# A change to a kernel

A Trainium2 kernel in Tile. Each change is traced through the code before it is run; then its result is given, and at the end why.

## The inputs

From the reference program:

~~~python
D_MODEL = 1024
BATCH = 1
SEQ = 512
DEPTH = 1
CHUNK = 64
N_MIXERS = 3
N_LAYERS_A = len(range(0, DEPTH, N_MIXERS))
N_LAYERS_B = len(range(1, DEPTH, N_MIXERS))
N_LAYERS_C = len(range(2, DEPTH, N_MIXERS))
RMS_EPS = 1e-6
D_FF = 4 * D_MODEL
CONV_W = 4
GDN_DK = 128
GDN_DV = 128
GDN_HEADS = D_MODEL // GDN_DK
GDN_QK = GDN_HEADS * GDN_DK
GDN_V = GDN_HEADS * GDN_DV
GDN_CONV_CH = 2 * GDN_QK + GDN_V
GDN_IN = GDN_CONV_CH + GDN_V + 2 * GDN_HEADS
S5_GROUP = 16
S5_GROUPS = D_MODEL // S5_GROUP
S5_STATE = 64
M2_INNER = 2 * D_MODEL
M2_HEAD_DIM = 64
M2_HEADS = M2_INNER // M2_HEAD_DIM
M2_GROUPS = 8
M2_HPG = M2_HEADS // M2_GROUPS
M2_STATE = 128
M2_BC = M2_GROUPS * M2_STATE
M2_CONV_CH = M2_INNER + 2 * M2_BC
M2_IN = M2_INNER + M2_CONV_CH + M2_HEADS
HEAD_DIM = 64
CONV_HEADS = 4
ATTN_HEADS = 8
SGU_HEADS = 4
CONV_W_2 = CONV_HEADS * HEAD_DIM
ATTN_W = ATTN_HEADS * HEAD_DIM
SGU_W = SGU_HEADS * HEAD_DIM
D_MIX = CONV_W_2 + ATTN_W + SGU_W
CONV_WIDTH = 3
def setup_inputs(seed=0):
    out = dict(first_inputs(seed))
    for name, value in second_inputs(seed + 1).items():
        if name != "x":
            out[name + "_2"] = value
    return out
def setup_inputs(seed=0):
    import zlib
    import numpy as np
    out = dict(_drawn_inputs(seed))
    spreads = {}
    factors = {'norm_mlp_g': 2.73,
     'gdn_o_norm_g': 3.709,
     'q_norm_g_2': 5.472,
     'k_norm_g_2': 7.43,
     'sgu_norm_g_2': 6.456,
     'sgu_b_2': 4.743,
     'norm3_g_2': 35.703}
    for name, (base, spread) in spreads.items():
        noise = np.random.default_rng([zlib.crc32(name.encode()), seed]).standard_normal(out[name].shape)
        drawn = base * np.exp(spread * noise) if base else spread * noise
        out[name] = __import__('jax').numpy.asarray(drawn.astype(out[name].dtype))
    for name, factor in factors.items():
        out[name] = (out[name] * factor).astype(out[name].dtype)
    return out
~~~

## The kernel

This version passes the check below. Parts that the changes do not touch are left out, as marked.

~~~python
from contextlib import ExitStack
import concourse.bass as bass
import concourse.tile as tile
from concourse import mybir
from concourse._compat import with_exitstack
F32 = mybir.dt.float32
R = mybir.dt.float32r
BF16 = mybir.dt.bfloat16
AF = mybir.ActivationFunctionType
ALU = mybir.AluOpType
MUL, ADD, SUB, MAX, MIN = ALU.mult, ALU.add, ALU.subtract, ALU.max, ALU.min
P = 128
T = 512
KD = 8
NH = 8
NC = 4
STEP = 655
MM = 213
TR = 107
US = 6
UM = 5
UK = 3
WR = 2
PACE = 2800
OD = 4500
RD = 2000
HD = 4500
GD = 5500
R0 = 2500
R1 = 7500
RO = 4000
PL = 5
SQ = 2500
OQ = 8000
LAG = 2
MD = 1800
MS = 4000
_SP = [
# ... lines 39 to 45 left out
NSP = _n
class Mix:
    def __init__(self):
        self.now = 0
        self.sides = []
        self.filler = None
    def add(self, gen, delay=0):
        self.sides.append([self.now + delay, len(self.sides), gen])
    def _step(self, s):
        try:
            cost, delay = next(s[2])
        except StopIteration:
            self.sides.remove(s)
            return
        self.now += cost
        s[0] = self.now + delay
    def tick(self, cost):
        self.now += cost
        while self.sides:
            s = min(self.sides, key=lambda s: s[0])
            if s[0] > self.now:
                return
            self._step(s)
    def wait(self):
        s = min(self.sides, key=lambda s: s[0])
        if s[0] > self.now + 200 and self.filler is not None:
            cost = next(self.filler, None)
            if cost is not None:
                self.now += cost
                return
            self.filler = None
        self.now = max(self.now, s[0])
        self._step(s)
    def drain(self):
        while self.sides:
            self.wait()
class Big:
    def __init__(self, pool, name, dt):
        self.pool, self.name, self.dt, self.t = pool, name, dt, [None, None]
    def half(self, i):
        if self.t[i] is None:
            self.t[i] = self.pool.tile([P, 4, T], self.dt, tag="b", name=self.name)
        return self.t[i]
    def __getitem__(self, k):
        return self.half(k // 4)[:, k % 4]
    def chunks(self, k):
        return self[k].rearrange("p (c i) -> p c i", c=NC)
    def group(self, hg, c):
        return self.half(hg)[:, :, c * P:(c + 1) * P]
@with_exitstack
def tile_gdn_then_mix(ctx: ExitStack, tc: tile.TileContext, A: dict, out: bass.AP):
# ... lines 97 to 99 left out
    cst = ctx.enter_context(tc.tile_pool(name="cst", bufs=1))
    wp = ctx.enter_context(tc.tile_pool(name="wp", bufs=2))
    bp = ctx.enter_context(tc.tile_pool(name="bp", bufs=17))
    kp = ctx.enter_context(tc.tile_pool(name="kp", bufs=3))
    up = ctx.enter_context(tc.tile_pool(name="up", bufs=4))
    sp = ctx.enter_context(tc.tile_pool(name="sp", bufs=2))
    psm = ctx.enter_context(tc.tile_pool(name="psm", bufs=2, space=bass.MemoryType.PSUM))
    psg = ctx.enter_context(tc.tile_pool(name="psg", bufs=6, space=bass.MemoryType.PSUM))
    dr = ctx.enter_context(tc.tile_pool(name="dr", bufs=1, space=bass.MemoryType.DRAM))
    mix = Mix()
    def big(name, dt=F32):
        return Big(bp, name, dt)
    def k4(name, dt=F32, shape=(P, 2 * T)):
        return kp.tile(list(shape), dt, tag="k4", name=name)
    def um(name, shape=(P, T)):
        return up.tile(list(shape), F32, tag="um", name=name, bufs=UM)
    def us(name, shape=(P, T)):
        return up.tile(list(shape), F32, tag="us", name=name, bufs=US)
    def uk(name, shape=(P, T)):
        return up.tile(list(shape), F32, tag="uk", name=name, bufs=UK)
    def st(name, shape):
        return sp.tile(list(shape), F32, tag=name, name=name)
    def pmm(shape=(P, T), name="mm"):
        return psm.tile(list(shape), F32, tag="mm", name=name)
    def pg(shape=(P, 4, P), name="pg"):
        return psg.tile(list(shape), F32, tag="g", name=name)
    def f(ap):
        return ap.bitcast(F32)
    def split(src, H, L, scale=1.0, eng=v, pin=False):
        i = s.activation(out=H, in_=src, func=AF.Copy, scale=scale)
        if pin:
            tc.keep_in_program_order(i)
        if isinstance(scale, float):
            eng.tensor_tensor(out=L, in0=src, in1=f(H), op=SUB)
        else:
            v.scalar_tensor_tensor(out=L, in0=src, scalar=scale, in1=f(H), op0=MUL, op1=SUB)
    stores = []
    def wunit(ap, eng=v):
        n = ap.shape[1]
        raw = wp.tile([P, 1024], F32, tag="wr", name="wr", bufs=WR)
        nc.sync.dma_start(out=raw[:, :n], in_=ap)
        while stores:
            nc.sync.dma_start(**stores.pop(0))
        H = wp.tile([P, 1024], R, tag="wh", name="wh")
        L = wp.tile([P, 1024], R, tag="wl", name="wl")
        s.copy(H[:, :n], raw[:, :n])
        eng.tensor_tensor(out=L[:, :n], in0=raw[:, :n], in1=f(H[:, :n]), op=SUB)
        return H, L
    def mm3(ps, wH, wL, xH, xL, first, last):
        pe.matmul(ps, lhsT=wH, rhs=xH, start=first, stop=False)
        pe.matmul(ps, lhsT=wH, rhs=xL, start=False, stop=False)
        pe.matmul(ps, lhsT=wL, rhs=xH, start=False, stop=last)
    def proj(w_ap, xH, xL, order=range(KD), eng=v, ps=None):
        H, L = w_ap if isinstance(w_ap, tuple) else wunit(w_ap, eng)
        ps = pmm() if ps is None else ps
        for i, k in enumerate(order):
            o = slice(k * P, (k + 1) * P)
            mm3(ps, H[:, o], L[:, o], xH[k], xL[k], i == 0, i == KD - 1)
            if i < KD - 1:
                mix.tick(STEP)
        mix.now += STEP
        return ps
    def rsqrt(alloc, m, shape, pin=False):
        y0 = alloc("rs_y", shape)
        ln = s.activation(out=y0, in_=m, func=AF.Ln)
        if pin:
            tc.keep_in_program_order(ln)
        s.activation(out=y0, in_=y0, func=AF.Exp, scale=-0.5)
        t = alloc("rs_t", shape)
        v.tensor_tensor(out=t, in0=y0, in1=y0, op=MUL)
        v.scalar_tensor_tensor(out=t, in0=t, scalar=-0.5, in1=m, op0=MUL, op1=MUL)
        v.scalar_tensor_tensor(out=t, in0=t, scalar=1.5, in1=y0, op0=ADD, op1=MUL)
        return t
    def table(name):
        tc.keep_in_program_order(nc.scalar.preload_act_table_set(name))
    def sq_acc(acc, src, first, scale=1.0, eng=g, pin=False):
        t = acc if first else um("sq")
        i = s.activation(out=t, in_=src, func=AF.Square, scale=scale)
        if pin:
            tc.keep_in_program_order(i)
        if not first:
            eng.tensor_tensor(out=acc, in0=acc, in1=t, op=ADD)
    def row_sums(acc):
        ps = pg((P, NC), "prow")
        for c in range(NC):
            pe.matmul(ps[:, c:c + 1], lhsT=acc[:, c * P:(c + 1) * P], rhs=ones[:, 0:1], start=True, stop=True)
        return ps
    def mean_eps(acc):
        m = st("mn", (P, NC))
        v.tensor_scalar(out=m, in0=row_sums(acc), scalar1=1.0 / 1024, scalar2=1e-6, op0=MUL, op1=ADD)
        return m
    def spread(col):
        ps = pg((P, T), "pspread")
        for c in range(NC):
            pe.matmul(ps[:, c * P:(c + 1) * P], lhsT=col[:, c:c + 1].to_broadcast([P, P]), rhs=ident, start=True, stop=True)
        return ps
    def row_form(ps, lhs, rhs):
        for c in range(NC):
            pe.matmul(ps[32 * c:32 * c + 32], lhsT=lhs(c), rhs=rhs(c), start=True, stop=True)
        return ps
    def mean_rows(acc):
        m = us("m", (P, P))
        ps = row_form(pg((P, P), "prow"), lambda c: ones, lambda c: acc[:, c * P:(c + 1) * P])
        v.tensor_scalar(out=m, in0=ps, scalar1=1.0 / 1024, scalar2=1e-6, op0=MUL, op1=ADD)
        return m
    def over_rows(dst, t, name):
        d = dr.tile([NC, P], F32, name=name)
        nc.sync.dma_start(out=d, in_=t[0:P:32])
        over(dst.rearrange("p (c i) -> p c i", c=NC), d)
    def store(ps, n, name):
        t = sp.tile([n, P], F32, tag="row", name="row", bufs=1)
        s.copy(t, ps)
        d = dr.tile([n, P], F32, name=name)
        nc.sync.dma_start(out=d, in_=t)
        return d
    def over(dst, d):
        n = dst.shape[0]
        nc.sync.dma_start(out=dst, in_=d.unsqueeze(0).to_broadcast([n] + list(d.shape)))
    ones = cst.tile([P, 32], F32, name="ones")
    ident = cst.tile([P, P], F32, name="ident")
    tri = cst.tile([P, P], F32, name="tri")
    prm = cst.tile([P, NSP], F32, name="prm")
    v.memset(ones, 1.0)
    table("natural_log_exp_and_others")
    def par(name, j=0, n=1):
        o, _ = _OFF[name]
        return prm[:, o + j:o + j + n]
    def raw_half(raw, ap, i):
        nc.sync.dma_start(out=raw[:, 512 * i:512 * i + 512], in_=ap[:, 512 * i:512 * i + 512])
    x = big("x")
    cs = A["cst"]
    w0 = [[wp.tile([P, 1024], dt, tag=tag, name=tag, bufs=n) for dt, tag, n in ((F32, "wr", WR), (R, "wh", 2), (R, "wl", 2))] for _ in range(2)]
    wab = us("wab", (P, KD, 32))
    def load_x(k):
        nc.sync.dma_start(out=x[k], in_=A["xT"][:, k])
    def load_w(w, i):
        o = slice(512 * i, 512 * i + 512)
        nc.sync.dma_start(out=w0[w][0][:, o], in_=A["wqkv"][(8, 0)[w]][:, o])
# ... lines 238 to 248 left out
    for k in (5, 6, 7):
        load_x(k)
    nc.sync.dma_start(out=ident, in_=cs[0])
    nc.sync.dma_start(out=tri, in_=cs[1])
    xH, xL = big("xH", R), big("xL", R)
    pab, pk0, pq0, pss = pg((P, T), "pab0"), pg((P, T), "mm"), pg((P, T), "mm"), pg((P, T), "pss0")
    sq = [(um if k < 4 else us)("sq") for k in range(KD)]
    def first(k, w):
        o = slice(k * P, (k + 1) * P)
        mm3((pk0, pq0)[w], w0[w][1][:, o], w0[w][2][:, o], xH[k], xL[k], k == 0, k == KD - 1)
    def first_ab(half):
        for j in range(4):
            k = 4 * half + j
            pe.matmul(pab[32 * j:32 * j + 32], lhsT=wab[:, k], rhs=x[k], start=half == 0, stop=half == 1)
    def first_sq(half):
        for j in range(4):
            pe.matmul(pss[32 * j:32 * j + 32], lhsT=ones, rhs=sq[4 * half + j], start=half == 0, stop=half == 1)
    def square(k):
        if k in (1, 3, 5):
            i = v.tensor_tensor(out=sq[k], in0=x[k], in1=x[k], op=MUL)
        else:
            i = s.activation(out=sq[k], in_=x[k], func=AF.Square)
        tc.keep_in_program_order(i)
    def split_w(w, i):
        o = slice(512 * i, 512 * i + 512)
        r_, H, L = w0[w]
        split(r_[:, o], H[:, o], L[:, o], pin=True)
    for k in range(KD):
        if k in (0, 4):
            split_w(0, k // 4)
        split(x[k], xH[k], xL[k], par("g1", k), pin=True)
        if k in (0, 4):
            split_w(1, k // 4)
# ... lines 282 to 292 left out
    ab, ssr = uk("ab"), uk("ssr")
    s.copy(ssr, pss)
    s.copy(ab, pab)
    sel = cst.tile([P, 32], F32, name="sel")
    v.tensor_reduce(out=sel, in_=ident.rearrange("p (j m) -> p m j", j=4), op=ADD, axis=mybir.AxisListType.X)
    first(4, 1)
    pm = pg((P, NC), "prow")
    for c in range(NC):
        pe.matmul(pm[:, c:c + 1], lhsT=ssr[:, c * P:(c + 1) * P], rhs=sel[:, 0:1], start=True, stop=True)
    m1 = st("mn", (P, NC))
    v.tensor_scalar(out=m1, in0=pm, scalar1=1.0 / 1024, scalar2=1e-6, op0=MUL, op1=ADD)
    r1 = cst.tile([P, NC], F32, name="r1")
    r1B = uk("r1B")
    v.tensor_copy(r1, rsqrt(st, m1, (P, NC)))
    pa = row_form(pg((P, P), "pab"), lambda c: sel, lambda c: ab[:, c * P:(c + 1) * P])
    abr = us("abr", (P, P))
    s.copy(abr, pa)
    first(5, 1)
    first(6, 1)
    s.copy(r1B, spread(r1))
    first(7, 1)
    cw = cst.tile([P, 24, 4], F32, name="cw")
    g.tensor_scalar(out=cw.rearrange("p a b -> p (a b)"), in0=par("conv", 0, 96), scalar1=0.5, scalar2=None, op0=MUL)
    goh = cst.tile([P, 1], F32, name="goh")
    g.tensor_scalar(out=goh, in0=par("go"), scalar1=0.5, scalar2=None, op0=MUL)
    gt = cst.tile([P, NC, NH], F32, name="gt")
    beta = cst.tile([P, NC, NH], F32, name="beta")
    ngt = cst.tile([P, NC, NH], F32, name="ngt")
    ea = cst.tile([P, NH], F32, name="ea")
    s.activation(out=ea, in_=par("alog", 0, NH), func=AF.Exp)
    gate_rows = []
    def gates():
        pt = pg((P, NC, 32), "pab")
        pe.transpose(pt.rearrange("p c m -> p (c m)"), abr, ident)
        a0, a1 = st("a0", (P, NC, NH)), st("a1", (P, NC, NH))
        ptr = us("ptr", (P, NC, 16))
        v.tensor_tensor(out=ptr, in0=pt[:, :, 0:16], in1=r1.unsqueeze(2).to_broadcast([P, NC, 16]), op=MUL)
        v.tensor_tensor(out=a0, in0=ptr[:, :, 0:NH], in1=par("dtb", 0, NH).unsqueeze(1).to_broadcast([P, NC, NH]), op=ADD)
        s.activation(out=beta, in_=ptr[:, :, NH:2 * NH], func=AF.Exp, scale=-1.0)
        s.activation(out=a1, in_=a0, func=AF.Abs)
        s.activation(out=a1, in_=a1, func=AF.Exp, scale=-1.0)
        s.activation(out=a1, in_=a1, func=AF.Ln, bias=1.0)
        v.scalar_tensor_tensor(out=a0, in0=a0, scalar=0.0, in1=a1, op0=MAX, op1=ADD)
        v.tensor_scalar(out=a0, in0=a0, scalar1=-1.0, scalar2=None, op0=MUL)
        v.tensor_tensor(out=gt, in0=a0, in1=ea.unsqueeze(1).to_broadcast([P, NC, NH]), op=MUL)
        v.tensor_scalar(out=beta, in0=beta, scalar1=1.0, scalar2=None, op0=ADD)
        v.reciprocal(out=beta, in_=beta)
        yield 100, GD
        pn = pg((P, NC, NH), "pn")
        pc = pg((NC * NH, P), "pc")
        pe.matmul(pc, lhsT=gt.rearrange("p c h -> p (c h)"), rhs=tri, start=True, stop=True)
        gate_rows.append(store(pc, NC * NH, "cum_d").rearrange("(c h) i -> h c i", h=NH))
        pe.matmul(pn, lhsT=tri, rhs=gt.rearrange("p c h -> p (c h)"), start=True, stop=True)
        v.tensor_scalar(out=ngt, in0=pn, scalar1=-1.0, scalar2=None, op0=MUL)
    kg, qg, kd, QK, N = big("kg"), big("qg"), big("kd"), big("QK"), big("N")
    Nd = bp.tile([P, 32, 32], F32, tag="b", name="Nd")
    ssk = cst.tile([P, NH, NC], F32, name="ssk")
    ssq = cst.tile([P, NH, NC], F32, name="ssq")
    sj = cst.tile([P, NH, NC], F32, name="sj")
    cd = cst.tile([P, NH, NC], F32, name="cd")
    def conv_silu(ps, m, dst=None):
        t = um("t")
        v.tensor_tensor(out=t, in0=ps, in1=r1B, op=MUL)
        u = um("u")
        s.activation(out=u, in_=t, func=AF.Copy, scale=cw[:, m, 3:4])
        for d in (1, 2, 3):
            v.scalar_tensor_tensor(out=u[:, d:], in0=t[:, :T - d], scalar=cw[:, m, 3 - d:4 - d], in1=u[:, d:], op0=MUL, op1=ADD)
        th = t
        s.activation(out=th, in_=u, func=AF.Tanh)
        u4 = u.rearrange("p (c i) -> p c i", c=NC)
        v.scalar_tensor_tensor(out=u4 if dst is None else dst, in0=th.rearrange("p (c i) -> p c i", c=NC), scalar=1.0,
                               in1=u4, op0=ADD, op1=MUL)
        return u4
    def head(h, kq):
        eg = us("eg", (P, NC, P))
        over(eg, gate_rows[0][h])
        yield 0, HD
        E = us("E", (P, NC, P))
        g.affine_select(out=E, in_=eg, pattern=[[0, NC], [1, P]], compare_op=ALU.is_ge, fill=-1e30, base=0, channel_multiplier=-1)
        s.activation(out=eg, in_=eg, func=AF.Exp)
        for c in range(NC):
            s.activation(out=E[:, c], in_=E[:, c], func=AF.Exp, bias=ngt[:, c, h:h + 1])
        g.tensor_copy(cd[:, h], eg[:, :, P - 1])
        yield 0, 200
        pk = pg(name="pk")
        for c in range(NC):
            pe.transpose(pk[:, c], kq[:, c, 0], ident)
        for c in range(NC):
            s.activation(out=st("jk", (P, P)), in_=pk[:, c], func=AF.Square, accum_out=ssk[:, h, c:c + 1])
        for c in range(NC):
            s.activation(out=kd.chunks(h)[:, c], in_=pk[:, c], func=AF.Copy, scale=E[:, c, P - 1:P])
        rk = st("rk", (P, NC))
        v.tensor_scalar(out=rk, in0=ssk[:, h], scalar1=1e-6, scalar2=None, op0=ADD)
        v.reciprocal(out=rk, in_=rk)
        v.tensor_tensor(out=sj[:, h], in0=rk, in1=beta[:, :, h], op=MUL)
        v.tensor_tensor(out=kg.chunks(h), in0=kq[:, :, 0], in1=eg, op=MUL)
        yield 4 * TR, 300
        pq = pg(name="pq")
        for c in range(NC):
            pe.transpose(pq[:, c], kq[:, c, 1], ident)
        for c in range(NC):
            s.activation(out=st("jk", (P, P)), in_=pq[:, c], func=AF.Square, accum_out=ssq[:, h, c:c + 1])
        v.tensor_tensor(out=qg.chunks(h), in0=kq[:, :, 1], in1=eg, op=MUL)
        yield 4 * TR, 300
        for half in range(2):
            pM = pg((P, 2, 2, P), "pM")
            for cc in range(2):
                c = 2 * half + cc
                pe.matmul(pM[:, cc], lhsT=kq[:, c, 0], rhs=kq[:, c], start=True, stop=True)
            for cc in range(2):
                c = 2 * half + cc
                v.scalar_tensor_tensor(out=N.chunks(h)[:, c], in0=pM[:, cc, 0], scalar=sj[:, h, c:c + 1], in1=E[:, c], op0=MUL, op1=MUL)
            v.tensor_tensor(out=QK.chunks(h)[:, 2 * half:2 * half + 2], in0=pM[:, :, 1], in1=E[:, 2 * half:2 * half + 2], op=MUL)
            if not half:
                yield 4 * MM, 300
        if h % 4 == 3:
            Nh = N.half(h // 4).rearrange("p h (c i) -> p (h c) i", c=NC)
            for b in range(4):
                q = slice(32 * b, 32 * b + 32)
                (s.copy if h == 7 else g.tensor_copy)(Nd[q, 4 * h - 12:4 * h + 4], Nh[q, :, q])
        yield 4 * MM, 0
    kq = k4("kq", shape=(P, NC, 2, P))
    mix.add(gates(), 0)
    mix.tick(0)
    conv_silu(pk0, 8, kq[:, :, 0])
    conv_silu(pq0, 0, kq[:, :, 1])
    mix.add(head(0, kq), 6500)
    for h in range(1, NH):
        kq = k4("kq", shape=(P, NC, 2, P))
        conv_silu(proj(A["wqkv"][8 + h], xH, xL), 8 + h, kq[:, :, 0])
        mix.tick(0)
        conv_silu(proj(A["wqkv"][h], xH, xL), h, kq[:, :, 1])
        mix.tick(0)
        mix.add(head(h, kq), 0)
        mix.tick(0)
    G_d = dr.tile([NH, P, T], F32, name="G_d")
    def gate(h):
        ps = proj(A["wgate"][h], xH, xL)
        z = um("z")
        v.tensor_tensor(out=z, in0=ps, in1=r1B, op=MUL)
        G = um("G")
        s.activation(out=G, in_=z, func=AF.Tanh, scale=0.5)
        v.scalar_tensor_tensor(out=G, in0=G, scalar=1.0, in1=z, op0=ADD, op1=MUL)
        stores.append(dict(out=G_d[h], in_=G))
        mix.tick(0)
    gate(0)
    gate(1)
    mix.drain()
    Z = k4("Z", shape=(P, 32, 32))
    Xd = k4("Xd", shape=(P, 32, 32))
    X = big("X")
    g.memset(Xd, 0.0)
    g.memset(Xd.rearrange("p a b -> p (a b)")[:, 0:1024:33], 1.0)
    for i in range(2):
        g.memset(X.half(i), 0.0)
    v.transpose(out=Z, in_=Nd.rearrange("p t i -> p i t"))
    for m in range(31, 0, -1):
        w = 32 - m
        t = us("bs", (P, 256))[:, 0:m * w].rearrange("p (a b) -> p a b", b=w)
        v.tensor_tensor(out=t, in0=Z[:, m, 0:m].unsqueeze(2).to_broadcast([P, m, w]),
                        in1=Xd[:, m, m:32].unsqueeze(1).to_broadcast([P, m, w]), op=MUL)
        v.tensor_tensor(out=Xd[:, 0:m, m:32], in0=Xd[:, 0:m, m:32], in1=t, op=SUB)
    for h in range(2, NH):
        gate(h)
    sk = cst.tile([P, NH, NC], F32, name="sk")
    ske = st("a0", (P, NH, NC))
    v.tensor_scalar(out=ske, in0=ssk, scalar1=1e-6, scalar2=None, op0=ADD)
    rsk = rsqrt(st, ske, (P, NH, NC))
    v.tensor_tensor(out=sk, in0=ske, in1=rsk, op=MUL)
    V = big("V")
    def v_side(h, vT):
        pv = pg(name="pv")
        for c in range(NC):
            pe.transpose(pv[:, c], vT[:, c], ident)
        v.tensor_tensor(out=V.chunks(h), in0=pv, in1=sk[:, h].unsqueeze(2).to_broadcast([P, NC, P]), op=MUL)
        yield 4 * TR, 0
    def merge(h):
        Xh, Nh = X.chunks(h), N.chunks(h)
        def quarter(a, b):
            return slice(32 * (2 * a + b), 32 * (2 * a + b) + 32)
        pq = [pg((P, NC, 32), "pq2") for _ in range(2)]
        for a in range(2):
            for c in range(NC):
                pe.matmul(pq[a][quarter(a, 1), c], lhsT=Nh[quarter(a, 0), c, quarter(a, 1)], rhs=XT[quarter(a, 0), NC * h + c], start=True, stop=True)
        Q = us("Q", (P, NC, 32))
        s.copy(Q[quarter(0, 1)], pq[0][quarter(0, 1)])
        v.tensor_copy(Q[quarter(1, 1)], pq[1][quarter(1, 1)])
        yield 4 * TR, MD
        px = [pg((P, NC, 32), "px") for _ in range(2)]
        for a in range(2):
            for c in range(NC):
                pe.matmul(px[a][quarter(a, 0), c], lhsT=Q[quarter(a, 1), c], rhs=XD[quarter(a, 1), NC * h + c], start=True, stop=True)
        s.activation(out=Xh[quarter(0, 0), :, quarter(0, 1)], in_=px[0][quarter(0, 0)], func=AF.Copy, scale=-1.0)
        v.tensor_scalar(out=Xh[quarter(1, 0), :, quarter(1, 1)], in0=px[1][quarter(1, 0)], scalar1=-1.0, scalar2=None, op0=MUL)
        yield 4 * TR, MD
        py = pg((64, NC, 64), "py")
        for c in range(NC):
            pe.transpose(py[:, c], Xh[0:64, c, 0:64], ident[0:64, 0:64])
        Y = us("Y", (64, NC, 64))
        s.copy(Y, py)
        yield 2 * TR, 800
        pp = pg((P, NC, 64), "pp")
        for c in range(NC):
            pe.matmul(pp[64:, c], lhsT=Nh[0:64, c, 64:], rhs=Y[:, c], start=True, stop=True)
        Pt = us("Pt", (P, NC, 64))
        s.copy(Pt[64:], pp[64:])
        yield 4 * 112, 800
        px = pg((64, NC, 64), "px")
        for c in range(NC):
            pe.matmul(px[:, c], lhsT=Pt[64:, c], rhs=Xh[64:, c, 64:], start=True, stop=True)
        s.activation(out=Xh[0:64, :, 64:], in_=px, func=AF.Copy, scale=-1.0)
        yield 4 * 112, 0
    def merges(hs):
        for h in hs:
            yield from merge(h)
    po_done = []
    pp_d = dr.tile([KD, P, T], F32, name="pp_d")
    def ple_load():
        pHL = bp.tile([P, 4, T], R, tag="b", name="pHL")
        for k in range(2):
            praw = us("praw")
            nc.sync.dma_start(out=praw, in_=A["pT"][:, k])
            split(praw, pHL[:, k], pHL[:, 2 + k])
        return pHL
    def ple(pHL):
        for m in range(KD):
            if m % 4 == 0:
                H, L = wunit(A["wple"][m // 4])
                yield 0
            ps = pg((P, T), "mm") if len(po_done) == 2 * NC else pmm()
            for k in range(2):
                o = ((m % 4) * 2 + k) * P
                mm3(ps, H[:, o:o + P], L[:, o:o + P], pHL[:, k], pHL[:, 2 + k], k == 0, k == 1)
                if k == 0:
                    yield STEP
            t = um("ppo")
            (v.tensor_copy if m % 2 else s.copy)(t, ps)
            nc.sync.dma_start(out=pp_d[m], in_=t)
            yield STEP
    XD, XT = k4("XD", shape=(P, 32, 32)), k4("XT", shape=(P, 32, 32))
    def inverse_blocks():
        v.transpose(out=XT.rearrange("p t j -> p j t"), in_=Xd)
        v.transpose(out=XD.rearrange("p t i -> p i t"), in_=Xd.rearrange("p j i -> p i j"))
        for i in range(2):
            Xh = X.half(i).rearrange("p h (c i) -> p (h c) i", c=NC)
            for b in range(4):
                q = slice(32 * b, 32 * b + 32)
                j = s.copy(Xh[q, :, q], XD[q, 16 * i:16 * i + 16])
                if i + b == 0:
                    tc.keep_in_program_order(j)
    for h in range(NH):
        w = wunit(A["wqkv"][16 + h])
        if h == 0:
            inverse_blocks()
        vT = conv_silu(proj(w, xH, xL), 16 + h)
        mix.tick(0)
        mix.add(v_side(h, vT), 6500)
        if h == 0:
            for i in range(2):
                mix.add(merges(range(i, NH, 2)), MS + 3000 * i)
        if h == PL:
            filler = ple(ple_load())
    next(filler)
    mix.filler = filler
    S = k4("S", shape=(P, NH, P))
    yH, yL = big("yH", R), big("yL", R)
    sso = cst.tile([P, NH, NC], F32, name="sso")
    sqe = cst.tile([P, NH, NC], F32, name="sqe")
    g.tensor_scalar(out=sqe, in0=ssq, scalar1=1e-6, scalar2=1.28e-4, op0=ADD, op1=MUL)
    def rec_out(c, hg, po):
        hs = slice(4 * hg, 4 * hg + 4)
        Gt = um("Gt", (P, 4, P))
        nc.sync.dma_start(out=Gt, in_=G_d[hs, :, c * P:(c + 1) * P].rearrange("h p i -> p h i"))
        for j in range(4):
            s.activation(out=st("jk", (P, P)), in_=po[:, j], func=AF.Square, accum_out=sso[:, 4 * hg + j, c:c + 1])
        mo = st("mo", (P, 4))
        v.scalar_tensor_tensor(out=mo, in0=sso[:, hs, c], scalar=1.0 / P, in1=sqe[:, hs, c], op0=MUL, op1=ADD)
        ro = rsqrt(st, mo, (P, 4))
        on = um("on", (P, 4, P))
        for j in range(4):
            s.activation(out=on[:, j], in_=po[:, j], func=AF.Copy, scale=ro[:, j:j + 1])
        yield 0, RO if c else RO + 1500
        pt = pg(name="pt")
        for j in range(4):
            pe.transpose(pt[:, j], on[:, j], ident)
        yt = Gt
        v.scalar_tensor_tensor(out=yt, in0=pt, scalar=goh, in1=Gt, op0=MUL, op1=MUL)
        split(yt, yH.group(hg, c), yL.group(hg, c))
        yield 4 * TR, 0
    def rec(hg):
        hs = slice(4 * hg, 4 * hg + 4)
        h4 = list(enumerate(range(4 * hg, 4 * hg + 4)))
        for c in range(NC):
            po = pg((P, 4, P), "po")
            if c:
                pr = pg(name="pr")
                for j, h in h4:
                    pe.matmul(pr[:, j], lhsT=kg.chunks(h)[:, c], rhs=S[:, h], start=True, stop=True)
                Rt = us("Rt", (P, 4, P))
                v.tensor_tensor(out=Rt, in0=V.group(hg, c), in1=pr, op=SUB)
                yield 4 * MM, 900
            else:
                Rt = V.group(hg, c)
            py = pg(name="pyy")
            for j, h in h4:
                pe.matmul(py[:, j], lhsT=X.chunks(h)[:, c], rhs=Rt[:, j], start=True, stop=True)
            y = us("y", (P, 4, P))
            v.tensor_tensor(out=y, in0=py, in1=sj[:, hs, c:c + 1].to_broadcast([P, 4, P]), op=MUL)
            yield 4 * MM, 900
            if c < NC - 1:
                pS = pg(name="pS")
                for j, h in h4:
                    pe.matmul(pS[:, j], lhsT=kd.chunks(h)[:, c], rhs=y[:, j], start=True, stop=True)
            for j, h in h4:
                if c:
                    pe.matmul(po[:, j], lhsT=qg.chunks(h)[:, c], rhs=S[:, h], start=True, stop=False)
                pe.matmul(po[:, j], lhsT=QK.chunks(h)[:, c], rhs=y[:, j], start=not c, stop=True)
            if c < NC - 1:
                if c:
                    for j, h in h4:
                        v.scalar_tensor_tensor(out=S[:, h], in0=S[:, h], scalar=cd[:, h, c:c + 1], in1=pS[:, j], op0=MUL, op1=ADD)
                else:
                    s.copy(S[:, hs], pS)
            po_done.append(c)
            mix.add(rec_out(c, hg, po), 100)
            yield (12 if 0 < c < 3 else 8) * MM, 600 if c else 1200
    def recs():
        table("natural_log_exp_and_others")
        yield 0, 0
        yield from rec(1)
    mix.add(rec(0), R0)
    mix.add(recs(), R1)
    while len(po_done) < 2 * NC:
        mix.wait()
    h = big("h")
    for k in range(0, KD, 2):
        nc.sync.dma_start(out=h.half(k // 4)[:, k % 4:k % 4 + 2], in_=A["xT"][:, k:k + 2])
    xH, xL = big("x1H", R), big("x1L", R)
    acc = uk("acc")
    for cost in mix.filler or ():
        mix.now += cost
    mix.filler = None
    head2 = [(wunit(A["wo"][m]), pmm()) for m in range(2)]
    def out_half(m, i):
        (H, L), ps = head2[m]
        t = slice(256 * i, 256 * i + 256)
        for k in range(KD):
            o = slice(k * P, (k + 1) * P)
            mm3(ps[:, t], H[:, o], L[:, o], yH[k][:, t], yL[k][:, t], k == 0, k == KD - 1)
            mix.tick(STEP // 2)
# ... lines 643 to 645 left out
    for m in range(KD):
        if m < 2:
            out_half(m, 1)
            ps = head2[m][1]
        else:
            ps = proj(A["wo"][m], yH, yL)
        v.tensor_tensor(out=h[m], in0=h[m], in1=ps, op=ADD)
# ... lines 653 to 655 left out
    def mlp(acc, xH, xL, w1, w2, final):
        def norm():
            m_ = mean_rows(acc)
            v.reciprocal(out=m_, in_=m_)
            over_rows(rr, m_, f"rr_d{len(rr_n)}")
            rr_n.append(0)
            yield 300, 0
        rr = uk("rr")
        mix.add(norm(), 8000)
        for half in range(2):
            fH = [big("fH", R) for _ in range(2)]
            fL = [big("fL", R) for _ in range(2)]
            for j in range(16):
                ps = proj(w1[16 * half + j], xH, xL)
                mix.tick(0)
                t = um("t")
# ... lines 672 to 675 left out
            for m in range(KD):
                ps = pmm()
                for q in range(2):
                    H, L = wunit(w2[4 * m + 2 * half + q])
# ... lines 680 to 684 left out
                v.tensor_tensor(out=t, in0=ps, in1=rr, op=MUL)
                (v if half else g).tensor_tensor(out=h[m], in0=h[m], in1=t, op=ADD)
                if half:
                    final(m)
    gfga = cst.tile([P, KD], F32, name="gfga")
# ... lines 690 to 692 left out
    def final1(m):
        e = v if m > 5 else g
        sq_acc(aA, h[m], m == 0, eng=e)
        sq_acc(aB, h[m], m == 0, scale=par("gf", m), eng=e)
        split(h[m], uH[m], uL[m], gfga[:, m:m + 1])
    mlp(acc, xH, xL, A["w1"], A["w2"], final1)
    rcB = uk("rcB")
    rfB = us("rfB")
    rct = cst.tile([P, NC], F32, name="rct")
    def norms():
        m1 = mean_rows(aA)
        ps = row_form(pg((P, P), "prow"), lambda c: ones, lambda c: aB[:, c * P:(c + 1) * P])
        W = us("W", (P, 4, P))
        rfr, m2, rcr = W[:, 0], W[:, 1], W[:, 2]
        v.tensor_copy(rfr, rsqrt(us, m1, (P, P)))
        v.tensor_tensor(out=m2, in0=ps, in1=rfr, op=MUL)
        v.scalar_tensor_tensor(out=m2, in0=m2, scalar=1.0 / 1024, in1=rfr, op0=MUL, op1=MUL)
        v.tensor_scalar(out=m2, in0=m2, scalar1=1e-6, scalar2=None, op0=ADD)
        v.tensor_tensor(out=rcr, in0=rfr, in1=rsqrt(us, m2, (P, P)), op=MUL)
        v.scalar_tensor_tensor(out=epsR, in0=m1, scalar=1e-6, in1=m2, op0=MUL, op1=MUL)
        over_rows(rcB, rcr, "rc_d")
        over_rows(rfB, rfr, "rf_d")
        yield
        ps = pg((P, P), "prc")
        pe.transpose(ps, rcr, ident)
        v.tensor_copy(rct, ps[:, 0:P:32])
        yield
    def scale_h():
        for m in range(KD):
            v.scalar_tensor_tensor(out=h[m], in0=h[m], scalar=par("gf", m), in1=rfB, op0=MUL, op1=MUL)
            yield 0, 3000
    sga, sgb = (bp.tile([P, 2048], F32, tag="b", name="sgc") for _ in range(2))
# ... lines 725 to 730 left out
    eye16, msk16 = cst.tile([P, P], BF16, name="eye16"), cst.tile([P, P], BF16, name="msk16")
    g.tensor_copy(eye16, ident)
    g.tensor_scalar(out=msk16, in0=tri, scalar1=-1e30, scalar2=None, op0=MUL)
    qg8 = cst.tile([P, 1], F32, name="qg8")
# ... lines 735 to 737 left out
    Vt = bp.tile([P, NC, T], F32, tag="b", name="Vt")
# ... lines 739 to 741 left out
    def token_major(units, n, kper, fin, hook=lambda u, i: None):
        pv = [pmm((P, n), "ptm") if n == T and c < 2 else pg((P, n), "ptm") for c in range(NC)]
        for u, ap in enumerate(units):
            H, L = wunit(ap)
            last = n == T and u == len(units) - 1
            for i in range(kper * NC):
                kk, c = (i % kper, i // kper) if last else (i // NC, (i + 2) % NC)
                k = u * kper + kk
                cs_ = slice(c * P, (c + 1) * P)
# ... lines 751 to 758 left out
    def cv_done(c, ps):
        s.activation(out=cv[:, c], in_=ps, func=AF.Gelu, scale=rct[:, c:c + 1])
    def v_done(c, ps):
        if c % 2:
            s.activation(out=Vt[:, c], in_=ps, func=AF.Copy, scale=rct[:, c:c + 1])
        else:
            v.tensor_scalar(out=Vt[:, c], in0=ps, scalar1=rct[:, c:c + 1], scalar2=None, op0=MUL)
    def sgu():
# ... lines 767 to 770 left out
        v.tensor_scalar(out=vm, in0=vm, scalar1=1.0 / 64, scalar2=1e-6, op0=MUL, op1=ADD)
        vr = rsqrt(st, vm, (P, 16), True)
        g.tensor_tensor(out=vn.rearrange("p (a e) -> p a e", e=64), in0=cvf.rearrange("p (a e) -> p a e", e=64),
                        in1=vr.unsqueeze(2).to_broadcast([P, 16, 64]), op=MUL)
# ... lines 775 to 777 left out
        for pr in range(2):
            psv = pg(name="psv")
            for c in range(NC):
                for j in range(2):
                    hd = 2 * pr + j
                    pe.matmul(psv[64 * j:64 * j + 64, c], lhsT=vn4[:, c, 64 * hd:64 * hd + 64], rhs=wsT[:, hd], start=True, stop=True)
            t = us("t", (P, NC, P))
            v.tensor_tensor(out=t, in0=psv, in1=bB[:, pr].unsqueeze(1).to_broadcast([P, NC, P]), op=ADD)
            tf = t.rearrange("p c i -> p (c i)")
# ... lines 787 to 789 left out
    def qk_norm(hp, qk, pcs):
        yield 0, SQ
        pss = pg((P, 2, P), "pss")
        for w in range(2):
            row_form(pss[:, w], lambda c: bd[:, 48:80], lambda c: qk[:, w, c * P:(c + 1) * P])
        mq = us("mq", (P, 2, P))
        v.scalar_tensor_tensor(out=mq, in0=pss, scalar=1.0 / 64, in1=epsR.unsqueeze(1).to_broadcast([P, 2, P]), op0=MUL, op1=ADD)
        rq = rsqrt(us, mq, (P, 2, P))
        d = dr.tile([NC, 2, 2, P], F32, name=f"rq_d{hp}")
        nc.sync.dma_start(out=d.rearrange("c e w i -> (c e) w i"), in_=rq[0:P:16])
# ... lines 800 to 809 left out
    def scores(hp, b2):
        q, k = ready[hp]
        if b2 == 0:
            wTs[hp] = [bp.tile([P, NC, T], F32, tag="b", name="wT") for _ in range(2)]
        pzs = [pg((P, T), "pz") for _ in range(2)]
        n = 0
        for qb in banks[b2]:
            w = (qb + 1) * P
            for e in range(2):
                rows = slice(64 * e, 64 * e + 64)
                pe.matmul(pzs[e][:, n:n + w], lhsT=q[rows, qb * P:qb * P + P], rhs=k[rows, 0:w], start=True, stop=False)
            for e in range(2):
                pe.matmul(pzs[e][:, n + w - P:n + w], lhsT=eye16, rhs=msk16, start=False, stop=True)
            n += w
        fly = []
        for e in range(2):
            pz = pzs[e][:, 0:n]
            a = us("a")[:, 0:n]
            s.activation(out=a, in_=pz, func=AF.Abs)
            s.activation(out=a, in_=a, func=AF.Exp, scale=-1.0)
            s.activation(out=a, in_=a, func=AF.Ln, bias=1.0)
            v.scalar_tensor_tensor(out=a, in0=pz, scalar=0.0, in1=a, op0=MAX, op1=ADD)
            v.tensor_tensor_scan(out=a[:, ::-1], data0=rst[b2 == 1][:, 0:n], data1=a[:, ::-1], initial=0.0, op0=MUL, op1=ADD)
            v.tensor_tensor(out=a, in0=pz, in1=a, op=SUB)
            s.activation(out=a, in_=a, func=AF.Exp)
            fly.append((hp, b2, e, a, n))
        return fly
    def weights(hp, b2, e, a, n):
        pt = pg(name="pwt")
        for j in range(n // P):
            pe.transpose(pt[:, j], a[:, j * P:(j + 1) * P], ident)
        j = 0
        for qb in banks[b2]:
            (s.copy if e else v.tensor_copy)(wTs[hp][e][:, 0:qb + 1, qb * P:(qb + 1) * P], pt[:, j:j + qb + 1])
            j += qb + 1
    def attn_out(hp):
        while "V" not in done:
            yield 0, 1000
        po = pg((P, T), "po2")
        for kb in range(NC):
# ... lines 850 to 853 left out
            if kb == 0:
                yield 8 * TR, 0
        s.copy(yH[2 + hp], po)
        v.tensor_tensor(out=yL[2 + hp], in0=po, in1=f(yH[2 + hp]), op=SUB)
        yield 8 * TR, 0
    def attend():
        seq = [(hp, b2, e) for hp in range(4) for b2 in range(3) for e in range(2)]
        fly = []
        for i in range(len(seq) + LAG):
            cost = 0
            if i < len(seq) and seq[i][2] == 0:
                hp, b2 = seq[i][:2]
                if b2 == 0:
                    while hp not in ready:
                        yield 0, 500
                    yield 0, RD
                fly += scores(*seq[i][:2])
                cost += fly[-1][-1] * 5 // 3
            if i >= LAG:
# ... lines 873 to 875 left out
                if w[1:3] == (2, 1):
                    mix.add(attn_out(w[0]), OD)
            yield cost, max(PACE - cost, 300)
    def conv_part(m):
# ... lines 880 to 887 left out
        y = um("yc")
        s.activation(out=y, in_=t, func=AF.Copy, scale=par("conv2", 3 * m + 2))
        for d in (1, 2):
            v.scalar_tensor_tensor(out=y[:, d:], in0=t[:, :T - d], scalar=par("conv2", 3 * m + 2 - d), in1=y[:, d:], op0=MUL, op1=ADD)
# ... lines 892 to 896 left out
    def qk_pair(hp):
        qk = k4("qk", shape=(P, 2, T))
        pcs = []
        for w in range(2):
            ps = proj(A["win2"][8 + 2 * hp + w], uH, uL)
            pc = um("pc")
            s.copy(pc, ps)
            s.activation(out=qk[:, w], in_=ps, func=AF.Square)
            pcs.append(pc)
            mix.tick(0)
        mix.add(qk_norm(hp, qk, pcs), 0)
    nrm = norms()
    token_major([A["wcv"][i] for i in range(2)], 256, 4, cv_done, lambda u, i: next(nrm) if (u, i) in ((0, 10), (1, 11)) else None)
    for m in range(2):
        ps = proj(A["win2"][m], uH, uL)
# ... lines 912 to 916 left out
    sg = sgu()
    mix.add(sg, next(sg)[1])
    mix.add(scale_h(), 0)
    mix.add(attend())
    qk_pair(0)
    qk_pair(1)
    token_major([A["wv"][i] for i in range(4)], 512, 2, v_done)
    done.add("V")
    qk_pair(2)
    qk_pair(3)
# ... lines 927 to 938 left out
    def final2(m):
        sq_acc(a3, h[m], m == 0, eng=v if m > 5 else g)
        split(h[m], uH[m], uL[m], par("g3", m))
    mlp(acc, xH, xL, A["w3"], A["w4"], final2)
    r3 = uk("r3")
    def norm3():
        over_rows(r3, rsqrt(us, mean_rows(a3), (P, P)), "r3_d")
        yield 300, 0
    mix.add(norm3(), 3000)
    for m in range(KD):
        pp = us("pp")
        nc.sync.dma_start(out=pp, in_=pp_d[m])
        t = um("t")
        def embed(cols, ps):
            v.tensor_tensor(out=t[:, cols], in0=ps, in1=r3[:, cols], op=MUL)
            s.activation(out=t[:, cols], in_=t[:, cols], func=AF.Sigmoid)
            v.tensor_tensor(out=t[:, cols], in0=t[:, cols], in1=pp[:, cols], op=MUL)
            v.tensor_tensor(out=t[:, cols], in0=t[:, cols], in1=h[m][:, cols], op=ADD)
            nc.sync.dma_start(out=out[:, m, cols], in_=t[:, cols])
# ... lines 958 to 962 left out
        H, L = wunit(A["wg"][m])
# ... lines 964 to 969 left out
def prep(inputs):
    import numpy as np
    def a(n):
        return np.asarray(inputs[n])
    def fm(x):
        d = x.shape[1]
        return np.ascontiguousarray(x.T.reshape(d // P, P, -1).transpose(1, 0, 2))
    def wt(w, kg=KD):
        K, M = w.shape
        nk, nm = K // P, M // P
        t = w.reshape(nk // kg, kg, P, nm, P).transpose(3, 0, 2, 1, 4)
        return np.ascontiguousarray(t.reshape(nm * (nk // kg), P, kg * P))
    def col(x):
        return x.reshape(-1, P).T
    w_in = a("gdn_w_in")[0]
    wple = a("w_ple_proj_2")[0]
    A = {
# ... lines 987 to 1010 left out
    gv = np.tile(a("sgu_norm_g_2")[0], (P, 1))
# ... lines 1012 to 1018 left out
    prm = {
# ... lines 1020 to 1026 left out
        "qg": np.tile(a("q_norm_g_2")[0], 2)[:, None],
        "kg": np.tile(a("k_norm_g_2")[0], 2)[:, None],
        "g2": col(a("norm2_g_2")[0]),
        "g3": col(a("norm3_g_2")[0]),
        "alog": np.tile(a("gdn_a_log")[0], (P, 1)),
        "dtb": np.tile(a("gdn_dt_bias")[0], (P, 1)),
# ... lines 1033 to 1040 left out
def kernel(**inputs):
# ... lines 1042 to 1044 left out
    A = prep(inputs)
    nc = bacc.Bacc("TRN2", target_bir_lowering=False, num_devices=1)
    aps = {n: nc.dram_tensor(f"in_{n}", a.shape, mybir.dt.from_np(a.dtype), kind="ExternalInput").ap() for n, a in A.items()}
    out = nc.dram_tensor("out_0", (P, KD, T), F32, kind="ExternalOutput").ap()
# ... lines 1049 to 1054 left out
~~~

## The check

Each version is built for the chip and then run in the instruction-level simulator with its race detector on. The run must end, and the outputs must be finite and agree with the reference within bounds. A version can fail by a data race, a semaphore race, a deadlock, NaN or inf, wrong values, a read of memory that it has not written, or a refusal by the build. The simulator fills memory that was never written with NaN and refuses most reads of bytes that still belong to an earlier tile. Tile gives a tile its slot at its first write; tiles of one tag take their slots in the order in which the code first writes them, while other ready work may be reordered; a deadlock over slots is found when the kernel is built. The race detector takes semaphore waits and drains, with what follows from them, as order. Queue order serves between TensorE's matmuls and transposes, except in the row-tile case below; on another engine it does not order a compute instruction's write after an earlier compute instruction's read, whatever the distance. It also counts as data races, when nothing orders them, two engines on one PSUM bank and 32-partition quadrant, reads included; two matmuls from different row tiles of one tiling mode into one bank and quadrant; and two Pool instructions in which different Q7 cores both read or both write the same 16 partitions, the cores being counted from each operand's start partition. A wait on an engine's compute instruction covers its earlier compute instructions. Most reads of SBUF or PSUM bytes last written under another tensor's name are refused, padding included.

## Change 1, to the kernel above

~~~diff
--- before.py
+++ after.py
@@ -386,7 +386,7 @@
         v.reciprocal(out=rk, in_=rk)
         v.tensor_tensor(out=sj[:, h], in0=rk, in1=beta[:, :, h], op=MUL)
         v.tensor_tensor(out=kg.chunks(h), in0=kq[:, :, 0], in1=eg, op=MUL)
-        yield 4 * TR, 300
+        yield 4 * TR, 2600
         pq = pg(name="pq")
         for c in range(NC):
             pe.transpose(pq[:, c], kq[:, c, 1], ident)
@@ -466,45 +466,50 @@
             pe.transpose(pv[:, c], vT[:, c], ident)
         v.tensor_tensor(out=V.chunks(h), in0=pv, in1=sk[:, h].unsqueeze(2).to_broadcast([P, NC, P]), op=MUL)
         yield 4 * TR, 0
-    def merge(h):
-        Xh, Nh = X.chunks(h), N.chunks(h)
+    def merge(hg):
+        Xg = X.half(hg).rearrange("p h (c i) -> p (h c) i", c=NC)
+        Ng = N.half(hg).rearrange("p h (c i) -> p (h c) i", c=NC)
         def quarter(a, b):
             return slice(32 * (2 * a + b), 32 * (2 * a + b) + 32)
-        pq = [pg((P, NC, 32), "pq2") for _ in range(2)]
-        for a in range(2):
-            for c in range(NC):
-                pe.matmul(pq[a][quarter(a, 1), c], lhsT=Nh[quarter(a, 0), c, quarter(a, 1)], rhs=XT[quarter(a, 0), NC * h + c], start=True, stop=True)
-        Q = us("Q", (P, NC, 32))
+        pq = [pg((P, 16, 32), "pq2") for _ in range(2)]
+        for n in range(16):
+            for a in range(2):
+                pe.matmul(pq[a][quarter(a, 1), n], lhsT=Ng[quarter(a, 0), n, quarter(a, 1)], rhs=XT[quarter(a, 0), 16 * hg + n], start=True, stop=True)
+        Q = us("Q", (P, 16, 32))
         s.copy(Q[quarter(0, 1)], pq[0][quarter(0, 1)])
         v.tensor_copy(Q[quarter(1, 1)], pq[1][quarter(1, 1)])
-        yield 4 * TR, MD
-        px = [pg((P, NC, 32), "px") for _ in range(2)]
-        for a in range(2):
-            for c in range(NC):
-                pe.matmul(px[a][quarter(a, 0), c], lhsT=Q[quarter(a, 1), c], rhs=XD[quarter(a, 1), NC * h + c], start=True, stop=True)
-        s.activation(out=Xh[quarter(0, 0), :, quarter(0, 1)], in_=px[0][quarter(0, 0)], func=AF.Copy, scale=-1.0)
-        v.tensor_scalar(out=Xh[quarter(1, 0), :, quarter(1, 1)], in0=px[1][quarter(1, 0)], scalar1=-1.0, scalar2=None, op0=MUL)
-        yield 4 * TR, MD
-        py = pg((64, NC, 64), "py")
-        for c in range(NC):
-            pe.transpose(py[:, c], Xh[0:64, c, 0:64], ident[0:64, 0:64])
-        Y = us("Y", (64, NC, 64))
-        s.copy(Y, py)
-        yield 2 * TR, 800
-        pp = pg((P, NC, 64), "pp")
-        for c in range(NC):
-            pe.matmul(pp[64:, c], lhsT=Nh[0:64, c, 64:], rhs=Y[:, c], start=True, stop=True)
-        Pt = us("Pt", (P, NC, 64))
-        s.copy(Pt[64:], pp[64:])
-        yield 4 * 112, 800
-        px = pg((64, NC, 64), "px")
-        for c in range(NC):
-            pe.matmul(px[:, c], lhsT=Pt[64:, c], rhs=Xh[64:, c, 64:], start=True, stop=True)
-        s.activation(out=Xh[0:64, :, 64:], in_=px, func=AF.Copy, scale=-1.0)
-        yield 4 * 112, 0
-    def merges(hs):
-        for h in hs:
-            yield from merge(h)
+        yield 16 * TR, MD
+        px = [pg((P, 16, 32), "px") for _ in range(2)]
+        for n in range(16):
+            for a in range(2):
+                pe.matmul(px[a][quarter(a, 0), n], lhsT=Q[quarter(a, 1), n], rhs=XD[quarter(a, 1), 16 * hg + n], start=True, stop=True)
+        s.activation(out=Xg[quarter(0, 0), :, quarter(0, 1)], in_=px[0][quarter(0, 0)], func=AF.Copy, scale=-1.0)
+        v.tensor_scalar(out=Xg[quarter(1, 0), :, quarter(1, 1)], in0=px[1][quarter(1, 0)], scalar1=-1.0, scalar2=None, op0=MUL)
+        yield 16 * TR, MD
+        Y, Pt = [], []
+        for i in range(2):
+            py = pg((64, 8, 64), "py")
+            for n in range(8):
+                pe.transpose(py[:, n], Xg[0:64, 8 * i + n, 0:64], ident[0:64, 0:64])
+            Y.append(us("Y", (64, 8, 64)))
+            (v.tensor_copy if i else s.copy)(Y[i], py)
+        yield 8 * TR, MD
+        for i in range(2):
+            pp = pg((P, 8, 64), "pp")
+            for n in range(8):
+                pe.matmul(pp[64:, n], lhsT=Ng[0:64, 8 * i + n, 64:], rhs=Y[i][:, n], start=True, stop=True)
+            Pt.append(us("Pt", (P, 8, 64)))
+            (v.tensor_copy if i else s.copy)(Pt[i][64:], pp[64:])
+        yield 16 * 160, MD
+        for i in range(2):
+            px = pg((64, 8, 64), "px")
+            for n in range(8):
+                pe.matmul(px[:, n], lhsT=Pt[i][64:, n], rhs=Xg[64:, 8 * i + n, 64:], start=True, stop=True)
+            if i:
+                v.tensor_scalar(out=Xg[0:64, 8:, 64:], in0=px, scalar1=-1.0, scalar2=None, op0=MUL)
+            else:
+                s.activation(out=Xg[0:64, 0:8, 64:], in_=px, func=AF.Copy, scale=-1.0)
+        yield 16 * 160, 0
     po_done = []
     pp_d = dr.tile([KD, P, T], F32, name="pp_d")
     def ple_load():
@@ -537,7 +542,8 @@
             Xh = X.half(i).rearrange("p h (c i) -> p (h c) i", c=NC)
             for b in range(4):
                 q = slice(32 * b, 32 * b + 32)
-                j = s.copy(Xh[q, :, q], XD[q, 16 * i:16 * i + 16])
+                put = g.tensor_copy if i else (s.copy, v.tensor_copy)[b % 2]
+                j = put(Xh[q, :, q], XD[q, 16 * i:16 * i + 16])
                 if i + b == 0:
                     tc.keep_in_program_order(j)
     for h in range(NH):
@@ -546,10 +552,10 @@
             inverse_blocks()
         vT = conv_silu(proj(w, xH, xL), 16 + h)
         mix.tick(0)
-        mix.add(v_side(h, vT), 6500)
+        mix.add(v_side(h, vT), 8500)
         if h == 0:
             for i in range(2):
-                mix.add(merges(range(i, NH, 2)), MS + 3000 * i)
+                mix.add(merge(i), MS + 5000 * i)
         if h == PL:
             filler = ple(ple_load())
     next(filler)
~~~

### Trace

**Step 1. The hunks in order.**
- `head`: the delay after the key part grows from 300 to 2600. Tags touched by the wait: `us` (eg, E), `k4` (kq).
- `merge` becomes per half of the heads: PSUM tiles `(P, 16, 32)` and `(64, 8, 64)` in tag `g`, larger `Q`, `Y`, `Pt` in tag `us`, matmul order n outer and a inner.
- `inverse_blocks`: copies of half 0 alternate between ScalarE and VectorE, those of half 1 go to Pool.
- `v_side` delay rises from 6500 to 8500.
- Two `merge(i)` sides start at MS + 5000·i, instead of `merges`.

**Step 2. The head delay.** One head now spans about 4500 + 200 + 428 + 2600 + 428 + 300 + 852 + 300 + 852, roughly 10500 units. Two projections between head starts cost 2·8·655 = 10480 before side costs, so at most about two heads overlap. Two heads need two `kq` slots and the next projection pair a third; `kp` has bufs=3. They need four `us` slots of six. The last heads are finished before `mix.drain()`. Nothing in the arithmetic changes.

**Step 3. New merge: banks and row tiles.** `(P, 16, 32)` fp32 is 512 values, 2 KiB, one bank. `(64, 8, 64)` is also 512. In the first loop, a=0 has K rows 0:32 and output 32:64 in `pq[0]`; a=1 has rows 64:96 and output 96:128 in `pq[1]`. Do two row tiles meet in one bank? No: each a has its own PSUM tile, which is what the Tile page asks for. In the second loop rows 32:64 write `px[0][0:32]` and rows 96:128 write `px[1][64:96]`, again in separate banks. The later products use one row tile per PSUM tile.

Every matmul has start=True over disjoint columns, and nothing accumulates, so clearing the bank's bits does no harm.

**Step 4. New merge: indices.** `Xg[:, n]` has n = 4·(h in half) + c. For hg=1, n=0, the index into XT is 16, which is NC·4 + 0. For n=15 it is 31, head 7 chunk 3. Middle trip n=6: head 5 chunk 2, old index 4·5+2 = 22 = 16+6. `Y[i]` is filled for n of 8i..8i+7 and read with the same i; `Pt[i][64:]` is written and read on 64:128. `Y` and `Pt` hold four `us` slots of six, with none needing a later one to free an earlier one. The values agree with the old code.

**Step 5. Inverse blocks.** Pool copies SBUF to SBUF, which is legal, with input and output starting on the same partition. `X.half(1)` was memset by Pool earlier, with cores counted from partition 0, while a copy from partition 32 starts at core 0. Is that overwrite ordered? It is a dependency on one tile, for which Tile generates semaphores; the lines show no critical section that removes it. This stays a small residual.

**Step 6. `v_side` delay against the readers of V.** `rec(1)` begins with `Rt = V.group(hg, c)` at c=0 and `pe.matmul(py[:, j], ..., rhs=Rt[:, j])`: heads 4 to 7, chunk 0. The writer for head 7 is `v_side(7)`. Tile orders a read after a write only if the write is emitted first, so what does `Mix` emit first?

Set now = 0 when `v_side(7)` is added. It is due at 8500 (formerly 6500). No tick follows before `mix.add(rec(0), R0)` at 2500 and `mix.add(recs(), R1)` at 7500. `next(filler)` changes no clock. `v_side(6)` was added one projection earlier: 5240 plus the 428 of `v_side(5)`, hence due at 2832. The merges, with 18800 of cost and a few 1800 delays, were over several heads ago.

**Step 7. The wait loop by hand.**
- Earliest is 2500; filler steps of 655 give now = 655, 1310, 1965, 2620 (at 1965, 2500 > 2165 still holds).
- `rec(0)` c=0, first part: cost 852, now 3472, due 4372.
- `v_side(6)` (2832): cost 428, now 3900; then it ends.
- 4372 > 4100: filler, now 4555.
- `rec(0)` second part: `rec_out` added at 4655; cost 8·213 = 1704, now 6259, due 6259 + 1200 = 7459.
- `rec_out` (4655): cost 0, due 6259 + 5500 = 11759.
- 7459 > 6459: filler, 6914; 7459 > 7114: filler, 7569. That is the seventh filler step, inside m=3, so the zero-cost yield of m=4 is not reached.
- `rec(0)` (7459, before recs at 7500): c=1, cost 852, now 8421, due 9321.
- `recs` (7500): `table(...)`, `yield 0, 0`, due 8421.
- Pending: recs 8421, `v_side(7)` 8500, rec(0) 9321, rec_out 11759. The minimum is recs.

So `rec(1)`'s first step is emitted before `v_side(7)`. The margin is 79 units. Could `v_side(6)` shift it? Due at 2832 or 3260, it still falls after 2500 and before 4372, with the same clock. With the old 6500 the side would have run before 7500, so the passing version had this order right.

**Step 8. What the read meets.** `V.half(1)` has its slot from `v_side(4)`, and heads 4, 5, 6 are written. Position 3, head 7, has no writer before the matmul with j=3. Are those bytes fresh or old? Pool `bp` has 17 slots; x, xH, xL, kg, qg, kd, QK, N take 16 and Nd the last, so `V.half(1)` stands in a slot that another tile used, and its head 7 region still carries that tile's bytes. The simulator refuses such a read. Tile cannot make the matmul wait for a write emitted later; it would only hold `v_side(7)` back behind the read.

**Step 9. Remaining places.** `V.half(1)` and pHL need slots; N's halves come free after the merges' fourth step, long before `v_side(4)`. No cycle appears. `rec(0)` reads heads 0 to 3, written long before.

**Step 10. Weighing.** The emission order in step 7 is fixed by Python arithmetic and does not depend on the schedule, so the read of V head 7 before its write is certain. The Pool overwrite of step 5 is only a remote alternative. Were the read not refused, wrong or NaN values would follow, but the refusal comes first. The forecast is a refused read of another tile's bytes.

Verdict before the run: it reads memory that it has not written, or goes out of bounds (chance of passing: 4 in 100).

### Result

The version read memory that it had not written, or went out of bounds.

~~~text
RuntimeError: Attempt to read data for sbuf tensor V_2384 (id: 363) accessed memory that's potentially conflicting with
  - N_1011 (line 87, id: 176)
~~~

## Trying a fix

Steps 6 to 8 found this fault: V_2384 is V.half(1), and the N_1011 bytes are head 7's unwritten part of its reused slot. The 8500 delay on v_side(7) set it off. Only that head must precede recs at 7500, so only its delay returns to 6500.

~~~diff
--- before.py
+++ after.py
@@ -553,5 +553,5 @@
         vT = conv_silu(proj(w, xH, xL), 16 + h)
         mix.tick(0)
-        mix.add(v_side(h, vT), 8500)
+        mix.add(v_side(h, vT), 8500 if h < NH - 1 else 6500)
         if h == 0:
             for i in range(2):
~~~

With 6500 against 7500, v_side(7) is always picked before recs, so the write of head 7 is emitted before rec(1) reads it; heads 0 to 6 keep the longer delay and come earlier still. No tile is added, and the slot order stays near that of the passing version. The refused read may have hidden a race of the Pool copies into X.half(1) with its memset, which would be a second fault; Tile probably orders that overwrite. Chance of passing: 80 in 100.

The patched version passed the check.

The run confirms that the refused read is gone; the patched version was not run on a chip. The patch cures the fault, since 6500 falls before 7500, and gives up the longer delay for head 7 alone. "Only that head must precede recs" is too narrow: `rec(1)` reads heads 4 to 7, and only head 7 was late. Raising `R1` above 8500 is another place to mend, untested.

## Why change 1 failed

The rule comes from the check: it refuses most reads of bytes that still belong to an earlier tile, this matmul's included. The order in which `V`'s writes and reads are emitted rests on the clock of `mix`, that is on its delays and costs; before the change, 6500 against `R1` at 7500 protected it.

A chip would be harmed (not run): the code issues the read before its producer, so the read cannot wait for it, and the earlier tile's leftovers enter the result.

The trace in hindsight. The forecast was right, and by the real cause. Steps 6 to 8 decided it, and the clock of step 7 holds on a recount: seven filler steps, three parts of `rec(0)` and one `v_side(6)` make 8421, against 8500. Step 7's account of the old delay also holds: with 6500 for every head the clock reaches 6436 after the second part of `rec(0)`, and `v_side(7)` then runs before `recs()`.

The doubt of step 5 about the Pool overwrite is settled for the simulator, since the patched version keeps those copies and passed.

To carry over. When a delay in a clock-driven emitter is changed, replay the clock up to each consumer: a producer whose due time (8500) falls behind a consumer's (7500) can be emitted after the read, and Tile cannot order a read after a write not yet emitted.
